# A change to a kernel

A Trainium2 kernel in raw Bass. Each change is traced through the code before it is run; then its result is given, and at the end why.

## The inputs

From the reference program:

~~~python
D_MODEL = 1024
BATCH = 1
SEQ = 512
DEPTH = 2
D_MIX = D_MODEL
D_LRU = D_MIX // 2
H_LRU = 8
LRU_BLK = D_LRU // H_LRU
CONV_W = 4
LRU_C = 8.0
D_NSA = D_MIX - D_LRU
HEAD_DIM = 64
N_HEADS = D_NSA // HEAD_DIM
N_KV = 2
GROUP = N_HEADS // N_KV
KV_W = N_KV * HEAD_DIM
CMP_LEN = 32
CMP_STRIDE = 16
CMP_HID = 256
SLC_BLK = 64
SLC_TOPK = 16
WINDOW = 512
WIN_QBLK = 128
SLC_QBLK = 64
ROPE_THETA = 10000.0
EPS = 1e-6
NEG = -1e30
FORCE_BONUS = 1e4
SCALE = HEAD_DIM ** -0.5
D_IN = 2 * D_LRU + 2 * D_NSA + 6 * KV_W + 3 * N_HEADS
kernel_name = 'hymba_griffin_nsa_hybrid'
F32 = jnp.float32
_drawn_inputs = setup_inputs
def setup_inputs(seed: int = 0) -> dict:
    key = jax.random.key(seed)
    ks = jax.random.split(key, 20)
    nrm = lambda k, shape, scale: jax.random.normal(k, shape, dtype=F32) * scale
    u = jax.random.uniform(ks[7], (DEPTH, D_LRU), dtype=F32, minval=0.9, maxval=0.999)
    a0 = u ** (1.0 / LRU_C)
    return {
        'x': nrm(ks[0], (BATCH, SEQ, D_MODEL), 1.0),
        'norm_g': 1.0 + nrm(ks[1], (DEPTH, D_MODEL), 0.02),
        'w_in': nrm(ks[2], (DEPTH, D_MODEL, D_IN), D_MODEL ** -0.5),
        'conv_w': nrm(ks[3], (DEPTH, CONV_W, D_LRU), CONV_W ** -0.5),
        'conv_b': nrm(ks[4], (DEPTH, D_LRU), 0.02),
        'lru_wa': nrm(ks[5], (DEPTH, H_LRU, LRU_BLK, LRU_BLK), LRU_BLK ** -0.5),
        'lru_ba': nrm(ks[6], (DEPTH, D_LRU), 0.02),
        'lru_wi': nrm(ks[8], (DEPTH, H_LRU, LRU_BLK, LRU_BLK), LRU_BLK ** -0.5),
        'lru_bi': nrm(ks[9], (DEPTH, D_LRU), 0.02),
        'lru_lambda': jnp.log(a0) - jnp.log1p(-a0),
        'cmp_pos_k': nrm(ks[10], (DEPTH, CMP_LEN, HEAD_DIM), 0.1),
        'cmp_pos_v': nrm(ks[11], (DEPTH, CMP_LEN, HEAD_DIM), 0.1),
        'cmp_k_w1': nrm(ks[12], (DEPTH, CMP_LEN * HEAD_DIM, CMP_HID), (CMP_LEN * HEAD_DIM) ** -0.5),
        'cmp_k_w2': nrm(ks[13], (DEPTH, CMP_HID, HEAD_DIM), CMP_HID ** -0.5),
        'cmp_v_w1': nrm(ks[14], (DEPTH, CMP_LEN * HEAD_DIM, CMP_HID), (CMP_LEN * HEAD_DIM) ** -0.5),
        'cmp_v_w2': nrm(ks[15], (DEPTH, CMP_HID, HEAD_DIM), CMP_HID ** -0.5),
        'w_out': nrm(ks[16], (DEPTH, D_MIX, D_MODEL), D_MIX ** -0.5),
        'final_g': 1.0 + nrm(ks[17], (D_MODEL,), 0.02),
    }
def setup_inputs(seed=0):
    import zlib
    import numpy as np
    out = dict(_drawn_inputs(seed))
    spreads = {}
    factors = {'norm_g': 4.944,
     'lru_ba': 8.0,
     'lru_bi': 8.0,
     'cmp_pos_k': 8.0,
     'cmp_pos_v': 3.366,
     'final_g': 2.875}
    for name, (base, spread) in spreads.items():
        noise = np.random.default_rng([zlib.crc32(name.encode()), seed]).standard_normal(out[name].shape)
        drawn = base * np.exp(spread * noise) if base else spread * noise
        out[name] = __import__('jax').numpy.asarray(drawn.astype(out[name].dtype))
    for name, factor in factors.items():
        out[name] = (out[name] * factor).astype(out[name].dtype)
    return out
~~~

## The kernel

This version passes the check below. Parts that the changes do not touch are left out, as marked.

~~~python
from contextlib import ExitStack
import numpy as np
import concourse.bass as bass
from concourse import mybir
F32, F32R, BF16 = mybir.dt.float32, mybir.dt.float32r, mybir.dt.bfloat16
ALU, ACT, AX = mybir.AluOpType, mybir.ActivationFunctionType, mybir.AxisListType
P = 128
D_MODEL, SEQ, DEPTH = 1024, 512, 2
D_LRU = D_NSA = 512
LRU_BLK, CONV_W = 64, 4
HD, N_KV, GROUP = 64, 2, 4
CMP_LEN, CMP_STRIDE, CMP_HID = 32, 16, 256
EPS, BIG = 1e-6, 1e30
KT = D_MODEL // P
TT = SEQ // P
CT = D_LRU // P
NC = SEQ // CMP_STRIDE - CMP_LEN // CMP_STRIDE + 1
NPAIR = CMP_LEN // 2
NBLK = N_KV * NC
NCOL = NBLK + 2
HT = CMP_HID // P
COL_U, COL_GL, COL_Q, COL_GN = 0, 512, 1024, 1536
COL_KC, COL_VC, COL_KS, COL_VS, COL_KW, COL_VW, COL_GATE = 2048, 2176, 2304, 2432, 2560, 2688, 2816
N_GATE, GATE_COLS = 24, 32
PG, PFG, PCW, PCB, PBA, PBI, PLAM, NPAR = 0, 16, 24, 56, 64, 72, 80, 88
N_STAGE, N_RING, N_PT, N_E, N_SWP = 4, 3, 3, 6, 2
N_PAIR_COL = 2 * P
FIRST_PIECES = (5, 6)
ROUND_PIECES = ((3,) * 4 + (2,) * 14 + (1,) * 6, (4,) * 4 + (3,) * 12 + (2,) * 8)
SECOND_PIECES, ROUND_AHEAD, TILE_GAP = 2, 2, 12
X_AHEAD, X_ON_ACT, N_WARM = 3, (3, 5, 7), 20
FIRST, SECOND, LAST = "kc", "vc", "vw"
GROUPS = [(0, 0), (0, 1), (0, 2), (1, 2), (1, 0), (1, 1), (2, 0), (2, 2), (2, 1), (3, 2), (3, 0), (3, 1)]
def group_order(i):
    return [group for group in GROUPS if group[0] == i]
def group_end(key):
    if key[0] == "C":
        return (key[1], 2) if key[2] == 1 else None
    return key[1:3] if key[3:] == (1, key[1]) else None
def probs_before(i, b, pair):
    if i == 0:
        return []
    if i == 1 or (i, b) == (2, 0):
        return [(i - 1, 0, pair), (i - 1, 1, pair)]
    return [(i, 0, pair)] if b else [(i - 1, 1, pair)]
def score_steps():
    steps = []
    for i in range(TT):
        heads = [(pair, r) for pair in range(2) for r in range(2)]
        if i < 2:
            n = 2 - i
            steps += [(i, (0, 1), tuple(heads[at:at + n])) for at in range(0, 4, n)]
        else:
            steps += [(i, (b,), (head,)) for b in range(2) for head in heads]
    return steps
def parts(step):
    return [(b, *head) for head in step[2] for b in step[1]]
def exp_parts(step, n):
    if len(step[1]) == 1:
        return [(0, n)]
    return [(at, g) for at, part in enumerate(parts(step)) if part[0] == n for g in range(N_KV)]
# ... lines 62 to 71 left out
            tiles = [("P", i, b, pair, k) for pair in range(2) for k in range(i + 1)]
# ... lines 73 to 84 left out
        for st in pieces[taken:taken + n]:
# ... lines 86 to 97 left out
        def put(st):
            nonlocal silus
            out.append(st)
            if st[0] == "SG":
                silus += 1
        def finish(n, i):
            due.setdefault(n, []).append(("Y", l, i))
            due.setdefault(n + 2, []).append(("YH", l, "n", i))
            due.setdefault(n + 5, []).append(("YL", l, "n", i))
# ... lines 107 to 144 left out
    turned = {key[1:4]: n for n, tiles in enumerate(rounds) for key in tiles if key[0] == "P"}
    def score(n):
        if not ahead:
            return []
        if any(turned[unit] > n for b, pair, _ in parts(ahead[0]) for unit in probs_before(ahead[0][0], b, pair)):
            return []
        return [ahead.pop(0)]
    def exps(step):
        return [("EX", l, step, n) for n in range(2)]
# ... lines 154 to 167 left out
        due_coefs += [key[1:3] for key in tiles if key[0] == "P" and key[3:] == (1 if key[1] else 0, 0)]
# ... lines 169 to 176 left out
def schedule():
    s = []
    for l in range(DEPTH):
        def z(name, early=()):
            if early:
                s.extend([("ZP", l, name, 0, KT // 2), *((st[0], l, *st[1:]) for st in early), ("ZP", l, name, KT // 2, KT)])
            else:
                s.append(("ZP", l, name, 0, KT))
            s.extend([("Z", l, name), ("HI", l)])
        def c1(kv, *parts):
            s.extend(("C1", l, kv, part) for part in parts)
        def add(*steps):
            s.extend((st[0], l, *st[1:]) for st in steps)
        if l == 0:
            add(*(("XT", m) for m in range(X_AHEAD)))
            for k in range(KT + 4):
                if k + X_AHEAD < KT:
                    add(("XT", k + X_AHEAD))
                if k < KT:
                    add(("ZP", "kc", k, k + 1))
                if k >= 4:
                    add(("ZP", "vc", k - 4, k - 3))
                if k == KT + 1:
                    add(("PAR",))
            add(("Z", "kc"), ("HI",), ("Z", "vc"), ("HI",), ("LO",), ("LO",))
            z("u0", (("RB",),))
            add(("EV", "kc"), ("EV", "vc"), ("FLAT", 0), ("SOFT0",), ("EV", "u0"), ("LO",), ("CONV", 0), ("SOFT1",))
        else:
            z("kc")
            add(("SS",), ("LO",))
# ... lines 207 to 260 left out
def stem(name):
    return name.rstrip("0123")
def ends_chunk(st):
    return st[0] in ("Z", "ON") or (st[0] == "F" and st[2] == KT - 1)
def chunk_of(st):
    return st[1] if st[0] == "F" else st
class Plan:
    def __init__(self, sched):
        self.split = []
# ... lines 270 to 272 left out
        for st in sched:
# ... lines 274 to 309 left out
        for at, st in enumerate(sched):
# ... lines 311 to 352 left out
    def pieces(key):
        if key[0] in ("ON", "OT"):
            return 2
        return 2 if key[0] == "Z" and stem(key[2]) in ("q", "gn") else 1
    @staticmethod
    def z_keys(key):
        return [key] if key[0] == "Z" else [(key[0], key[1], 2 * key[2] + mm) for mm in range(2)]
    @staticmethod
    def use(uses, key, who, banks):
        def last(bank):
            return max((n for n, u in enumerate(uses) if u[2] == bank), default=-1)
        bank = min(range(banks), key=last)
        uses.append((key, who, bank, last(bank)))
    def freed(self, uses, n):
        who = uses[n][1]
        return who, sum(u[1] == who for u in uses[:n + 1])
def hybrid_trunk(nc, x, norm_g, w_in, conv_w, conv_b, lru_wa, lru_ba, lru_wi, lru_bi, lru_lambda,
# ... lines 370 to 372 left out
    plan = Plan(sched)
# ... lines 374 to 376 left out
    with ctx:
        def sb(name, shape, dt=F32):
            return ctx.enter_context(nc.sbuf_tensor(name, shape, dt))
        def sem(name):
            return ctx.enter_context(nc.semaphore(name))
        def psum(name, n):
            return [ctx.enter_context(nc.psum_tensor(f"{name}{k}", [P, SEQ], F32)) for k in range(n)]
        xT = sb("xT", [P, KT, SEQ])
        h_hi, h_lo = sb("h_hi", [P, KT, SEQ], F32R), sb("h_lo", [P, KT, SEQ], F32R)
        y_hi, y_lo = sb("y_hi", [P, CT, SEQ], F32R), sb("y_lo", [P, CT, SEQ], F32R)
        stage = sb("stage", [P, N_STAGE, KT * P])
        w_hi, w_lo = sb("w_hi", [P, N_RING, KT * P], F32R), sb("w_lo", [P, N_RING, KT * P], F32R)
# ... lines 389 to 395 left out
        ident, ones = sb("ident", [P, P]), sb("ones", [P, P])
        ident_b, causal_b = sb("ident_b", [P, 2, P], BF16), sb("causal_b", [P, 2, P], BF16)
        E = sb("E", [P, N_E, SEQ])
# ... lines 399 to 405 left out
        par, posT = sb("par", [P, NPAR]), sb("posT", [P, 2, DEPTH, NPAIR])
# ... lines 407 to 422 left out
        x_tok = probs[:, :, :].rearrange("p (t a) n -> p t (a n)", t=TT)
# ... lines 424 to 426 left out
        UC, A = [probs[:, 0, :], probs[:, 1, :]], [probs[:, 2, :], probs[:, 3, :]]
        M, IU = [probs[:, 4, :], probs[:, 5, :]], [probs[:, 6, :], probs[:, 7, :]]
        THR, THI, TH, SQ = (probsT[:, n, :] for n in range(4))
        wide_c = probsT[:, N_PT, :]
        yn_hi, yn_lo = q_st[:, 0:GROUP, :], q_st[:, GROUP:2 * GROUP, :]
        z_ps, s_ps, t_ps = psum("z_ps", 2), psum("s_ps", 2), psum("t_ps", 2)
        (o_ps,), (a_ps,) = psum("o_ps", 1), psum("a_ps", 1)
        x_banks = [*t_ps, s_ps[0]]
        o_banks, z_banks, aux_banks = [o_ps, a_ps], [*z_ps, o_ps], [a_ps, s_ps[1]]
        x_in = [sem(f"x_in{c}") for c in range(TT)]
        norm_in, par_in, tab_in, small_in = sem("norm_in"), sem("par_in"), sem("tab_in"), sem("small_in")
        x_turned, x_copied, x_copied_act, x_squared, x_mean = sem("x_turned"), sem("x_copied"), sem("x_copied_act"), sem("x_squared"), sem("x_mean")
        staged = [sem(f"staged{k}") for k in range(N_STAGE)]
        stored = sem("stored")
        hi_split, lo_dve, cmp_used = sem("hi_split"), sem("lo_dve"), sem("cmp_used")
        z_full, z_dve = sem("z_full"), sem("z_dve")
        gates_full, gates_read = sem("gates_full"), sem("gates_read")
        a_full, a_dve, a_act = sem("a_full"), sem("a_dve"), sem("a_act")
        s_full, t_full = sem("s_full"), sem("t_full")
        dve_link, pool_link = sem("dve_link"), sem("pool_link")
        first_consts = sem("first_consts")
        consts, lam_ok, exp_lam, lru_par = sem("consts"), sem("lam_ok"), sem("exp_lam"), sem("lru_par")
        x_new, h_hi_ok, h_lo_ok = sem("x_new"), sem("h_hi_ok"), sem("h_lo_ok")
# ... lines 450 to 463 left out
        N_CONST = 7
        def wait_x(eng, m):
            on_act = sum(k in X_ON_ACT for k in range(m + 1))
            if m in X_ON_ACT:
                eng.wait_ge(x_copied_act, on_act)
            else:
                eng.wait_ge(x_copied, m + 1 - on_act)
        def wait_z(eng, key):
            before = plan.z[z_no[key]][3]
            if before >= 0:
                who, count = plan.freed(plan.z, before)
                eng.wait_ge(z_free[who], count)
        def wait_aux(eng, key):
            before = plan.aux[aux_no[key]][3]
            if before >= 0:
                who, count = plan.freed(plan.aux, before)
                eng.wait_ge(a_free[who], count)
        def z_bank(key):
            return z_banks[plan.z[z_no[key]][2]]
        def aux_bank(key):
            return aux_banks[plan.aux[aux_no[key]][2]]
        def e_slot(key):
            return E[:, e_no[key] % N_E, :]
        def stage_of(key):
            return stage[:, load_no[key] % N_STAGE, :]
        def gate_part(key):
            return stage_of(key)[:, 0:KT * GATE_COLS].rearrange("p (k n) -> p k n", k=KT)
        def hi_count(n):
            return sum(key[2] != "gate" for key in plan.split[:n + 1])
        def split_into(n):
            key, slot = plan.split[n], n % N_RING
            if key[0] == "OT":
                return [h[:, 2 * key[2]:2 * key[2] + 2, :].rearrange("p a n -> p (a n)") for h in (h_hi, h_lo)]
            return [w_hi[:, slot, :], w_lo[:, slot, :]]
        def fin_half(t, c):
            return xT[:, c * CT:(c + 1) * CT, t * P:(t + 1) * P]
        def out_half(t, c):
            return out[0][t * P:(t + 1) * P, c * SEQ:(c + 1) * SEQ].rearrange("p (m j) -> p m j", j=P)
        def per_layer(things, l):
            return len(things) // DEPTH * l
        def wait_low(eng, n):
            eng.wait_ge(lo_dve, n + 1)
        def prob_cols(i, b):
            return b * (i + 1) * P if i < 2 else 0
        def wait_turned(eng, key):
            d = data_no[key]
            eng.wait_ge(pt_dve if d % 2 else pt_act, d // 2 + 1)
        def wait_turn_bank(eng, n):
            if n >= 2:
                old = plan.turns[n - 2]
                if old[1] == "B":
                    eng.wait_ge(spread_ok, plan.coef_no[(old[0], old[2], old[3])] + 1)
                else:
                    wait_turned(eng, old)
        def o_bank(l, i, b):
            return o_banks[group_no[(l, i, b)] % 2]
        def flat_in(eng, l, kv, g):
            name, c = ("kc", "vc")[kv], 2 * l + kv
            eng.wait_ge(z_dve, plan.freed(plan.z, z_no[("Z", l, name)])[1])
            if c >= 1:
                eng.wait_ge(a_full, aux_no[("C1", (c - 1) // 2, (c - 1) % 2)] + 1)
            if kv == 0 and l >= 1:
                eng.wait_ge(t_full, per_layer(plan.turns, l))
            tokens = e_slot((l, name))[g * HD:(g + 1) * HD, :].rearrange("p (c j h) -> p h j c", j=NPAIR // 2, h=2)
            for h in range(2):
# ... lines 529 to 535 left out
        def x_part(eng, c):
            cols = slice(c * 2 * P, (c + 1) * 2 * P)
            eng.dma_start(x_tok[:, :, cols], x[0].rearrange("(t p) n -> p t n", p=P)[:, :, cols]).then_inc(x_in[c], 16)
        def chunk_done(n):
            return z_no[plan.z_keys(plan.split[n])[-1]] + 1
        block = ctx.enter_context(nc.Block())
        @block.sync
        def _(sync):
            def load(n):
                key = plan.loads[n]
                if n >= N_STAGE:
                    old = plan.loads[n - N_STAGE]
                    if old[0] == "C1":
                        if old[3] == 3:
                            sync.wait_ge(a_full, aux_no[old[:3]] + 1)
                        else:
                            sync.wait_ge(cmp_used, 3 * (2 * old[1] + old[2]) + old[3] + 1)
                    else:
                        sync.wait_ge(hi_split, hi_count(split_no[old]))
                        wait_low(sync, split_no[old])
                slot, done = stage_of(key), staged[n % N_STAGE]
                if key[0] == "C1":
                    _, l, kv, c = key
                    w = (cmp_k_w1, cmp_v_w1)[kv][l]
                    sync.dma_start(slot.rearrange("p (j n) -> p j n", j=4),
                                   w[c * 4 * P:(c + 1) * 4 * P, :].rearrange("(j p) n -> p j n", p=P)).then_inc(done, 16)
                    return
                if key[0] == "OT":
                    _, l, r = key
                    for g in range(N_KV):
                        at = D_LRU + (g * GROUP + r) * HD
                        sync.dma_start(slot[g * HD:(g + 1) * HD, :], w_out[l][at:at + HD, :]).then_inc(done, 16)
                    return
                dst = slot.rearrange("p (k n) -> p k n", k=KT)
                if key[0] in ("OL", "ON"):
                    _, l, j = key
                    dst2 = slot.rearrange("p (k n) -> p k n", k=CT)
                    cols = w_out[l][:, j * 2 * P:(j + 1) * 2 * P]
                    if key[0] == "OL":
                        sync.dma_start(dst2, cols[0:D_LRU, :].rearrange("(k p) n -> p k n", p=P)).then_inc(done, 16)
                        return
                    for g in range(N_KV):
                        sync.dma_start(dst2[g * HD:(g + 1) * HD, :, :],
                                       cols[D_LRU + g * GROUP * HD:D_LRU + (g + 1) * GROUP * HD, :]
                                       .rearrange("(r d) n -> d r n", d=HD)).then_inc(done, 16)
                    return
                _, l, name = key
                w = w_in[l].rearrange("(k p) n -> p k n", p=P)
                if stem(name) in ("q", "gn"):
                    at = (COL_Q if stem(name) == "q" else COL_GN) + int(name[-1]) * HD
                    for g in range(N_KV):
                        src = w[:, :, at + g * GROUP * HD:at + g * GROUP * HD + HD]
                        sync.dma_start(dst[:, :, g * HD:(g + 1) * HD], src).then_inc(done, 16)
                elif name == "gate":
                    sync.dma_start(gate_part(key),
                                   w[:, :, COL_GATE + N_GATE - GATE_COLS:COL_GATE + N_GATE]).then_inc(done, 16)
                else:
                    at = {"u": COL_U, "gl": COL_GL, "kc": COL_KC, "vc": COL_VC, "ks": COL_KS, "vs": COL_VS,
                          "kw": COL_KW, "vw": COL_VW}[stem(name)]
                    at += int(name[-1]) * P if name[-1].isdigit() else 0
                    sync.dma_start(dst, w[:, :, at:at + P]).then_inc(done, 16)
            def small_weights(l):
                if l == 0:
                    sync.wait_ge(consts, N_CONST)
                else:
                    sync.wait_ge(gates_full, 2 * CT * l)
                    sync.wait_ge(a_dve, plan.freed(plan.aux, aux_no[("HID", l - 1, 1)])[1])
                for ab, w in enumerate((lru_wa, lru_wi)):
                    for h in range(2):
                        at = (ab ^ h) * LRU_BLK
                        sync.dma_start(w_gates[h * HD:(h + 1) * HD, :, at:at + LRU_BLK],
                                       w[l].rearrange("(t h) i j -> h i t j", h=2)[h]).then_inc(small_in, 16)
                for kv, w in enumerate((cmp_k_w2, cmp_v_w2)):
                    sync.dma_start(w2[:, kv, :, :], w[l].rearrange("(m p) d -> p m d", p=P)).then_inc(small_in, 16)
            x_part(sync, 0)
            load(0)
            x_part(sync, 2)
            load(1)
            load(2)
            for at, src in ((PFG, final_g.rearrange("(m p) -> m p", p=P)),
                            (PCW, conv_w.rearrange("l j (t p) -> (l j t) p", p=P)),
                            (PCB, conv_b.rearrange("l (t p) -> (l t) p", p=P)),
                            (PBA, lru_ba.rearrange("l (t p) -> (l t) p", p=P)),
                            (PLAM, lru_lambda.rearrange("l (t p) -> (l t) p", p=P))):
                sync.dma_start(par_row[at:at + src.shape[0], :], src).then_inc(par_in, 16)
            for h in range(2):
                sync.dma_start(par_row[PBI:PLAM, (1 - h) * LRU_BLK:(2 - h) * LRU_BLK],
# ... lines 623 to 627 left out
            load(3)
            sync.dma_start(cosT[:, :], rope_cos).then_inc(tab_in, 16)
            for a in range(4):
                sync.dma_start(sinT[32 * a:32 * a + 32, :], rope_sin[32 * (a ^ 1):32 * (a ^ 1) + 32, :]).then_inc(tab_in, 16)
            small_weights(0)
            for n in range(N_STAGE, len(plan.loads)):
                load(n)
                if plan.loads[n][0] == "OL" and plan.loads[n][2] == 0 and plan.loads[n][1] + 1 < DEPTH:
                    small_weights(plan.loads[n][1] + 1)
            sync.wait_ge(rot_ok, len(plan.rope))
            for c, tab in enumerate((cosT, sinT)):
                sync.dma_start(tab[:, :], final_g[c * SEQ:(c + 1) * SEQ].partition_broadcast(P)).then_inc(fin_g, 16)
            for t in range(TT):
                for c, done in enumerate((fin_act, fin_dve)):
# ... lines 642 to 646 left out
        def _(pool):
            links = [0]
            def link(ins):
                links[0] += 1
                ins.then_inc(pool_link, 1)
                pool.wait_ge(pool_link, links[0])
# ... lines 653 to 682 left out
            def add_square(tag, m):
                n = tag * KT + m
                pool.wait_ge(squared, n + 1)
                if m == 0:
                    pool.tensor_copy(sq_acc, sq_tmp).then_inc(sq_added, 1)
                else:
                    pool.wait_ge(sq_added, n)
                    pool.tensor_tensor(sq_acc, sq_acc, sq_tmp, ALU.add).then_inc(sq_added, 1)
            def root(tag):
                if tag < 0:
                    pool.wait_ge(x_mean, 1)
                else:
                    pool.wait_ge(a_dve, plan.freed(plan.aux, aux_no[("ss", tag)])[1])
                pool.tensor_tensor(rt[:, :], ms[:, :], mhalf[:, :], ALU.pow).then_inc(root_ok, 1)
            root(-1)
            for st in sched:
                kind = st[0]
                if kind == "ON":
                    for m in (2 * st[2], 2 * st[2] + 1):
                        add_square(st[1], m)
                elif kind == "NORM":
# ... lines 704 to 720 left out
        def _(act):
            def split_hi(n):
                key = plan.split[n]
                if key[2] == "gate":
                    return
                act.wait_ge(staged[load_no[key] % N_STAGE], plan.staged_at[key])
                if key[0] == "OT":
                    act.wait_ge(z_full, z_no[("Z", key[1], f"gn{GROUP - 1}")] + 1)
                elif n >= N_RING:
                    act.wait_ge(z_full, chunk_done(n - N_RING))
                act.activation(split_into(n)[0], stage_of(key), ACT.Copy).then_inc(hi_split, 1)
            def norm_tile(tag, m):
                n = tag * KT + m
                if tag + 1 < DEPTH:
                    col = PG + KT + n
                    act.activation(h_hi[:, m, :], xT[:, m, :], ACT.Copy, scale=par[:, col:col + 1]).then_inc(h_hi_ok, 1)
                if n >= 1:
                    act.wait_ge(sq_added, n)
                act.activation(sq_tmp, xT[:, m, :], ACT.Square).then_inc(squared, 1)
            def rstd_in(tag):
                act.wait_ge(a_full, aux_no[("rb", tag)] + 1)
                act.activation(rstd[:, :], aux_bank(("rb", tag))[:, :], ACT.Copy).then_inc(a_act, 1)
            def evicted(l, name):
                act.wait_ge(z_dve, plan.freed(plan.z, z_no[("Z", l, name)])[1])
            act.dma_start(par_row[PG:PG + DEPTH * KT, :], norm_g.rearrange("l (m p) -> (l m) p", p=P)).then_inc(norm_in, 16)
            x_part(act, 1)
            x_part(act, 3)
            act.wait_ge(first_consts, 1)
            act.activation(table[:, :], ones[:, 0:1], ACT.Copy)
            act.wait_ge(a_dve, 1)
            def x_squares(t):
                act.activation(dump[t].rearrange("p a n -> p (a n)"), x_tok[:, t, :], ACT.Square,
                               accum_out=x_sq[:, t:t + 1]).then_inc(x_squared, 1)
            for m in range(KT):
                if m in X_ON_ACT:
                    act.wait_ge(x_turned, m + 1)
                    act.activation(xT[:, m, :], x_banks[m % X_AHEAD][:, :], ACT.Copy).then_inc(x_copied_act, 1)
                wait_x(act, m)
                act.activation(h_hi[:, m, :], xT[:, m, :], ACT.Copy, scale=par[:, PG + m:PG + m + 1]).then_inc(h_hi_ok, 1)
                if m in (1, 4):
                    split_hi(m // 4)
            for c in range(TT):
                act.wait_ge(x_in[c], 16)
            x_squares(0)
            x_squares(1)
            split_hi(2)
            x_squares(2)
            x_squares(3)
            split = N_RING
            for st in sched:
                kind = st[0]
                if kind == "ON":
                    act.wait_ge(x_new, KT * st[1] + 2 * st[2] + 1)
                    norm_tile(st[1], 2 * st[2])
# ... lines 775 to 779 left out
                if kind == "SOFT0":
                    act.wait_ge(lam_ok, 1)
                    act.activation(soft[:, 2, :], soft[:, 1, :], ACT.Exp, scale=-1.0).then_inc(exp_lam, 1)
                if kind == "TANH":
                    _, l, name = st
                    evicted(l, name)
                    act.activation(silu_g[:, int(name[-1]), :], e_slot((l, name)), ACT.Tanh, scale=0.5).then_inc(gate_tanh, 1)
                elif kind == "GATES":
                    _, l, t = st
# ... lines 789 to 791 left out
                    for h in range(2):
                        act.wait_ge(gates_full, 2 * n + h + 1)
                        for ab, (dst, bias) in enumerate(((THR, hba), (THI, hbi))):
                            of = slice((ab ^ h) * LRU_BLK, ((ab ^ h) + 1) * LRU_BLK)
                            act.activation(dst[h * LRU_BLK:(h + 1) * LRU_BLK, :], t_ps[h][of, :], ACT.Tanh, bias=bias[of, n:n + 1],
                                           scale=0.5).then_inc(gates_read, 1)
                    act.wait_ge(gates_read, 4 * n + 4)
                    if n == 0:
# ... lines 800 to 904 left out
                elif kind == "FSCALE":
                    t = st[2]
                    act.wait_ge(fin_root, t + 1)
                    act.wait_ge(fin_read, 2 * t + 1)
                    act.activation(fin_half(t, 0), fin_half(t, 0), ACT.Copy, scale=fin_rt[:, t:t + 1]).then_inc(fin_act, 1)
                    if t == TT - 1:
                        act.wait_ge(fin_act, TT)
                        act.dma_start(out_half(t, 0), fin_half(t, 0)).then_inc(stored, 16)
        @block.vector
        def _(dve):
            links = [0]
            def link(ins):
                links[0] += 1
                ins.then_inc(dve_link, 1)
                dve.wait_ge(dve_link, links[0])
            def square_mean(t):
                dve.wait_ge(fin_squared, 2 * t + 2)
                dve.scalar_tensor_tensor(out=fin_ms[:, t:t + 1], in0=fin_sq[:, t, 0:1], scalar=EPS, in1=fin_sq[:, t, 1:2],
                                         op0=ALU.add, op1=ALU.add).then_inc(fin_mean, 1)
            def h_low(tag, m):
                n = (tag + 1) * KT + m
                dve.wait_ge(h_hi_ok, n + 1)
                dve.scalar_tensor_tensor(out=h_lo[:, m, :], in0=xT[:, m, :], scalar=par[:, PG + n:PG + n + 1],
                                         in1=h_hi[:, m, :].bitcast(F32), op0=ALU.mult, op1=ALU.subtract).then_inc(h_lo_ok, 1)
            def split_lo(n):
                key = plan.split[n]
                if key[2] == "gate":
                    dve.wait_ge(staged[load_no[key] % N_STAGE], plan.staged_at[key])
                    if key[1] >= 1:
                        dve.wait_ge(z_full, z_no[("Z", key[1] - 1, "gate")] + 1)
                    scale = par[:, PG + KT * key[1]:PG + KT * (key[1] + 1)].rearrange("p (k a) -> p k a", a=1)
                    dve.tensor_tensor(gate_w[:, :, :], gate_part(key), scale.to_broadcast([P, KT, GATE_COLS]),
                                      ALU.mult).then_inc(lo_dve, 1)
                    return
                dve.wait_ge(hi_split, hi_count(n))
                hi, lo = split_into(n)
                dve.tensor_tensor(lo, stage_of(plan.split[n]), hi.bitcast(F32), ALU.subtract).then_inc(lo_dve, 1)
            def mean_square(tag):
                dve.wait_ge(a_full, aux_no[("ss", tag)] + 1)
                dve.tensor_scalar(ms[:, :], aux_bank(("ss", tag))[:, 0:TT], 1.0 / D_MODEL, EPS, ALU.mult, ALU.add).then_inc(a_dve, 1)
            def diagonal(tag):
                dve.wait_ge(root_ok, tag + 2)
                for t in range(TT):
                    ins = dve.tensor_scalar(diag[:, t * P:(t + 1) * P], ident[:, :], rt[:, t:t + 1], None, ALU.mult)
                ins.then_inc(diag_ok, 1)
# ... lines 950 to 985 left out
            def lambda_in():
                dve.wait_ge(a_dve, 3)
                dve.tensor_scalar(hba[:, :], par[:, PBA:PBA + 8], 0.5, None, ALU.mult)
                dve.tensor_scalar(hbi[:, :], par[:, PBI:PBI + 8], 0.5, None, ALU.mult)
                link(dve.tensor_scalar(LG, lam, -1.0, None, ALU.mult))
                dve.tensor_tensor(soft[:, 1, :], lam, LG, ALU.max).then_inc(lam_ok, 1)
# ... lines 992 to 1003 left out
                link(dve.scalar_tensor_tensor(out=LG, in0=RC, scalar=2.0, in1=LG, op0=ALU.mult, op1=ALU.add))
                dve.tensor_scalar(nsp[:, :], LG, -4.0, None, ALU.mult)
                link(dve.tensor_scalar(psp[:, :], LG, 4.0, None, ALU.mult))
                dve.tensor_copy(soft[:, 1, :], psp[:, :]).then_inc(lru_par, 1)
            def x_copy(m):
                dve.wait_ge(x_turned, m + 1)
                dve.tensor_copy(xT[:, m, :], x_banks[m % X_AHEAD][:, :]).then_inc(x_copied, 1)
            dve.wait_ge(a_full, aux_no["norm"] + 1)
            dve.tensor_copy(par[:, 0:DEPTH * KT], aux_bank("norm")[:, 0:DEPTH * KT]).then_inc(a_dve, 1)
            dve.wait_ge(a_dve, 1)
            x_copy(0)
            for m in range(1, KT):
                if m not in X_ON_ACT:
                    x_copy(m)
                h_low(-1, m - 1)
                if m in (1, 5):
                    split_lo(m // 4)
            h_low(-1, KT - 1)
            split_lo(2)
            dve.wait_ge(x_squared, TT)
            dve.tensor_scalar(ms[:, :], x_sq[:, :], 1.0 / D_MODEL, EPS, ALU.mult, ALU.add).then_inc(x_mean, 1)
            diagonal(-1)
            dve.wait_ge(a_full, aux_no["params"] + 1)
            dve.tensor_copy(par[:, DEPTH * KT:NPAR], aux_bank("params")[:, DEPTH * KT:NPAR]).then_inc(a_dve, 1)
            dve.wait_ge(a_full, aux_no["pos"] + 1)
            dve.tensor_copy(posT[:, :, :, :], aux_bank("pos")[:, 0:2 * DEPTH * NPAIR]
# ... lines 1030 to 1032 left out
            def spread(v):
                return v[:, :, :].rearrange("p i (h a) -> p (i h) a", a=1).to_broadcast([P, TT * 8, NC])
            for st in sched:
                kind = st[0]
                if kind == "ON":
                    _, l, j = st
                    for m in (2 * j, 2 * j + 1):
                        key = ("ON", l, m)
                        dve.wait_ge(z_full, z_no[key] + 1)
                        dve.wait_ge(z_dve, plan.freed(plan.z, z_no[("OL", l, m)])[1])
                        dve.tensor_tensor(xT[:, m, :], xT[:, m, :], z_bank(key)[:, :], ALU.add).then_inc(x_new, 1)
                        if l + 1 < DEPTH and m % 2 == 0:
                            h_low(l, m)
# ... lines 1046 to 1068 left out
                    def tap(j):
                        c = PCW + (CONV_W * l + j) * CT + t
                        return upad[:, j:j + SEQ], par[:, c:c + 1]
# ... lines 1072 to 1242 left out
                elif kind == "OLE":
                    key = ("OL", *st[1:])
                    dve.wait_ge(z_full, z_no[key] + 1)
                    dve.tensor_tensor(xT[:, st[2], :], xT[:, st[2], :], z_bank(key)[:, :], ALU.add).then_inc(z_dve, 1)
                elif kind == "NORM":
                    mean_square(st[1])
# ... lines 1249 to 1265 left out
                    dve.tensor_scalar(fin_half(t, 1), fin_half(t, 1), fin_rt[:, t:t + 1], None, ALU.mult).then_inc(fin_dve, 1)
        @block.tensor
        def _(pe):
            def z_piece(key, p):
                n = split_no[key]
                slot, l = n % N_RING, key[1]
                if p == 0:
                    pe.wait_ge(hi_split, hi_count(n))
                    wait_low(pe, n)
                if key[0] == "Z":
                    out, at, k, first, last = key, p * P, p, p == 0, p == KT - 1
                    x_hi, x_lo = h_hi[:, k, :], h_lo[:, k, :]
                    if key[2] == FIRST:
                        if l >= 1 and p == 0:
                            pe.wait_ge(o_done, per_layer(plan.groups, l))
                        pe.wait_ge(h_lo_ok, KT * l + k + 1)
                else:
                    mm, k = divmod(p, CT)
                    out, at, first, last = (key[0], l, 2 * key[2] + mm), 2 * P * k + P * mm, k == 0, k == CT - 1
                    hi, lo = (yn_hi, yn_lo) if key[0] == "ON" else (y_hi, y_lo)
                    x_hi, x_lo = hi[:, k, :], lo[:, k, :]
                if first:
                    wait_z(pe, out)
                bank = z_bank(out)[:, :]
                pe.matmul(bank, w_hi[:, slot, at:at + P], x_hi, start=first, stop=False)
                pe.matmul(bank, w_hi[:, slot, at:at + P], x_lo, start=False, stop=False)
                ins = pe.matmul(bank, w_lo[:, slot, at:at + P], x_hi, start=False, stop=last)
                if last:
                    ins.then_inc(z_full, 1)
            def gate_chunk(key):
                n = split_no[key]
                bank = z_bank(key)
                wait_low(pe, n)
                wait_z(pe, key)
                for step in range(KT // 4):
                    for j in range(4):
                        k = 4 * step + j
                        ins = pe.matmul(bank[j * GATE_COLS:(j + 1) * GATE_COLS, :], gate_w[:, k, :], xT[:, k, :],
                                        start=(step == 0), stop=(step == KT // 4 - 1), skip_group_check=True)
                ins.then_inc(z_full, 1)
# ... lines 1306 to 1324 left out
            def sum_squares(tag):
                wait_aux(pe, ("ss", tag))
                pe.wait_ge(o_done, per_layer(plan.groups, tag + 1))
                pe.wait_ge(exp_ok, plan.exps[per_layer(plan.steps, tag + 1)])
                pe.wait_ge(sq_added, KT * (tag + 1))
                for t in range(TT):
                    ins = pe.matmul(aux_bank(("ss", tag))[:, t:t + 1], sq_acc[:, t * P:(t + 1) * P], ones[:, 0:1], start=True, stop=True)
                ins.then_inc(a_full, 1)
            def spread_rstd(tag):
                wait_aux(pe, ("rb", tag))
                pe.wait_ge(diag_ok, tag + 2)
                pe.matmul(aux_bank(("rb", tag))[:, :], ones[:, :], diag, start=True, stop=True).then_inc(a_full, 1)
# ... lines 1337 to 1410 left out
                                    probsT[0:rows, d % N_PT, g * 2 * P:(g + 1) * 2 * P],
                                    start=first, stop=last, skip_group_check=True)
                ins.then_inc(pv_done, 1)
            def turn_x(m):
                if m % 2 == 0:
                    pe.wait_ge(x_in[m // 2], 16)
                if m >= X_AHEAD:
                    wait_x(pe, m - X_AHEAD)
                for t in range(TT):
                    ins = pe.transpose(x_banks[m % X_AHEAD][:, t * P:(t + 1) * P], x_tok[:, t, m * P:(m + 1) * P], ident[:, :])
                ins.then_inc(x_turned, 1)
            def turn_params():
                pe.wait_ge(par_in, 16 * 9)
                pe.transpose(aux_bank("params")[:, 0:NPAR], par_row[0:NPAR, :], ident[0:NPAR, 0:NPAR]).then_inc(a_full, 1)
                wait_aux(pe, "pos")
                n_pos = 2 * DEPTH * NPAIR
                pe.transpose(aux_bank("pos")[:, 0:n_pos], pos_row[0:n_pos, :], ident[0:n_pos, 0:n_pos]).then_inc(a_full, 1)
            n_norm = DEPTH * KT
            pe.wait_ge(first_consts, 1)
            for _ in range(N_WARM):
                pe.transpose(o_ps[:, 0:P], ident[:, :], ident[:, :])
            pe.wait_ge(norm_in, 16)
            pe.transpose(aux_bank("norm")[:, 0:n_norm], par_row[0:n_norm, :], ident[0:n_norm, 0:n_norm]).then_inc(a_full, 1)
            for st in sched:
                kind = st[0]
                if kind == "ZP" and st[2] == "gate":
                    gate_chunk(("Z", *st[1:3]))
# ... lines 1438 to 1441 left out
                    if st[2] == 0:
                        pe.wait_ge(ynsa_lo, TT * (st[1] + 1))
                    for k in range(KT):
                        z_piece(st, k)
                elif kind == "XT":
                    turn_x(st[2])
                elif kind == "PAR":
                    turn_params()
                elif kind == "SS":
                    sum_squares(st[1] - 1)
                elif kind == "RB":
                    spread_rstd(st[1] - 1)
                elif kind == "G":
                    out_piece(*st[1:])
                elif kind == "GATES":
# ... lines 1457 to 1461 left out
                    for h in range(2):
                        if n >= 1:
                            pe.wait_ge(gates_read, 4 * n - 2 + 2 * h)
                        rows = slice(h * LRU_BLK, (h + 1) * LRU_BLK)
                        pe.matmul(t_ps[h][:, :], w_gates[rows, t, :], UC[t % 2][rows, :], start=True, stop=True).then_inc(gates_full, 1)
                elif kind == "C1":
                    _, l, kv, part = st
# ... lines 1469 to 1472 left out
                    bank = aux_bank(("C1", l, kv))
                    pe.wait_ge(staged[load_no[st] % N_STAGE], plan.staged_at[st])
                    w1 = stage_of(st).rearrange("p (j n) -> p j n", j=4)
                    for j in range(4):
# ... lines 1477 to 1536 left out
_INS = ["x", "norm_g", "w_in", "conv_w", "conv_b", "lru_wa", "lru_ba", "lru_wi", "lru_bi", "lru_lambda",
        "cmp_pos_k", "cmp_pos_v", "cmp_k_w1", "cmp_k_w2", "cmp_v_w1", "cmp_v_w2", "w_out", "final_g"]
def rope_tables():
    inv = np.float32(1.0) / np.float32(10000.0) ** (np.arange(0, HD, 2, dtype=np.float32) / np.float32(HD))
    ang = (np.arange(SEQ, dtype=np.float32)[:, None] * inv[None, :].astype(np.float32)).astype(np.float32)
    c, s = np.cos(ang).T.astype(np.float32), np.sin(ang).T.astype(np.float32)
    return np.ascontiguousarray(np.concatenate([c] * 4)), np.ascontiguousarray(np.concatenate([s, -s] * 2))
def kernel(**inputs):
    import concourse.bacc as bacc
    from concourse.bass_utils import run_bass_kernel_spmd
    nc = bacc.Bacc("TRN2", target_bir_lowering=False, num_devices=1)
    arrays, args = {}, []
    named = [(name, np.ascontiguousarray(inputs[name])) for name in _INS]
    for name, a in [*named, *zip(("rope_cos", "rope_sin"), rope_tables())]:
        arrays[f"in_{name}"] = a
        args.append(nc.dram_tensor(f"in_{name}", a.shape, mybir.dt.from_np(a.dtype), kind="ExternalInput").ap())
    args.append(nc.dram_tensor("out", (1, SEQ, D_MODEL), F32, kind="ExternalOutput").ap())
    hybrid_trunk(nc, *args)
    return run_bass_kernel_spmd(nc, [arrays], core_ids=[0]).results[0]["out"]
~~~

## The check

Each version is built for the chip and then run in the instruction-level simulator with its race detector on. The run must end, and the outputs must be finite and agree with the reference within bounds. A version can fail by a data race, a semaphore race, a deadlock, NaN or inf, wrong values, a read of memory that it has not written, or a refusal by the build. The simulator fills memory that was never written with NaN and refuses most reads of bytes that still belong to an earlier tile.

## Change 1, to the kernel above

~~~diff
--- before.py
+++ after.py
@@ -28,7 +28,8 @@
 FIRST_PIECES = (5, 6)
 ROUND_PIECES = ((3,) * 4 + (2,) * 14 + (1,) * 6, (4,) * 4 + (3,) * 12 + (2,) * 8)
 SECOND_PIECES, ROUND_AHEAD, TILE_GAP = 2, 2, 12
-X_AHEAD, X_ON_ACT, N_WARM = 3, (3, 5, 7), 20
+X_ON_ACT, N_WARM, N_IDLE = (3, 5, 7), 10, 6
+HALF = KT * P // 2
 FIRST, SECOND, LAST = "kc", "vc", "vw"
 GROUPS = [(0, 0), (0, 1), (0, 2), (1, 2), (1, 0), (1, 1), (2, 0), (2, 2), (2, 1), (3, 2), (3, 0), (3, 1)]
 def group_order(i):
@@ -188,16 +189,8 @@
         def add(*steps):
             s.extend((st[0], l, *st[1:]) for st in steps)
         if l == 0:
-            add(*(("XT", m) for m in range(X_AHEAD)))
-            for k in range(KT + 4):
-                if k + X_AHEAD < KT:
-                    add(("XT", k + X_AHEAD))
-                if k < KT:
-                    add(("ZP", "kc", k, k + 1))
-                if k >= 4:
-                    add(("ZP", "vc", k - 4, k - 3))
-                if k == KT + 1:
-                    add(("PAR",))
+            add(("XT", 0), ("XT", 1), ("IDLE", N_IDLE), ("XT", 2), ("XT", 3), ("ZP", "kc", 0, 3), ("XT", 4), ("XT", 5), ("ZP", "kc", 3, 4),
+                ("XT", 6), ("XT", 7), ("ZP", "kc", 4, KT), ("ZP", "vc", 0, 3), ("PAR",), ("ZP", "vc", 3, KT))
             add(("Z", "kc"), ("HI",), ("Z", "vc"), ("HI",), ("LO",), ("LO",))
             z("u0", (("RB",),))
             add(("EV", "kc"), ("EV", "vc"), ("FLAT", 0), ("SOFT0",), ("EV", "u0"), ("LO",), ("CONV", 0), ("SOFT1",))
@@ -431,13 +424,14 @@
         yn_hi, yn_lo = q_st[:, 0:GROUP, :], q_st[:, GROUP:2 * GROUP, :]
         z_ps, s_ps, t_ps = psum("z_ps", 2), psum("s_ps", 2), psum("t_ps", 2)
         (o_ps,), (a_ps,) = psum("o_ps", 1), psum("a_ps", 1)
-        x_banks = [*t_ps, s_ps[0]]
+        x_banks = [*t_ps, s_ps[0], o_ps]
         o_banks, z_banks, aux_banks = [o_ps, a_ps], [*z_ps, o_ps], [a_ps, s_ps[1]]
         x_in = [sem(f"x_in{c}") for c in range(TT)]
         norm_in, par_in, tab_in, small_in = sem("norm_in"), sem("par_in"), sem("tab_in"), sem("small_in")
         x_turned, x_copied, x_copied_act, x_squared, x_mean = sem("x_turned"), sem("x_copied"), sem("x_copied_act"), sem("x_squared"), sem("x_mean")
         staged = [sem(f"staged{k}") for k in range(N_STAGE)]
         stored = sem("stored")
+        first_w, first_hi, lo_pool = sem("first_w"), sem("first_hi"), sem("lo_pool")
         hi_split, lo_dve, cmp_used = sem("hi_split"), sem("lo_dve"), sem("cmp_used")
         z_full, z_dve = sem("z_full"), sem("z_dve")
         gates_full, gates_read = sem("gates_full"), sem("gates_read")
@@ -503,6 +497,8 @@
             return len(things) // DEPTH * l
         def wait_low(eng, n):
             eng.wait_ge(lo_dve, n + 1)
+            if n < 2:
+                eng.wait_ge(lo_pool, n + 1)
         def prob_cols(i, b):
             return b * (i + 1) * P if i < 2 else 0
         def wait_turned(eng, key):
@@ -608,7 +604,9 @@
                 for kv, w in enumerate((cmp_k_w2, cmp_v_w2)):
                     sync.dma_start(w2[:, kv, :, :], w[l].rearrange("(m p) d -> p m d", p=P)).then_inc(small_in, 16)
             x_part(sync, 0)
-            load(0)
+            for half, done in enumerate((first_w, staged[0])):
+                sync.dma_start(stage[:, 0, half * HALF:(half + 1) * HALF].rearrange("p (k n) -> p k n", k=KT // 2),
+                               w_in[0].rearrange("(k p) n -> p k n", p=P)[:, half * KT // 2:(half + 1) * KT // 2, COL_KC:COL_KC + P]).then_inc(done, 16)
             x_part(sync, 2)
             load(1)
             load(2)
@@ -694,6 +692,10 @@
                 else:
                     pool.wait_ge(a_dve, plan.freed(plan.aux, aux_no[("ss", tag)])[1])
                 pool.tensor_tensor(rt[:, :], ms[:, :], mhalf[:, :], ALU.pow).then_inc(root_ok, 1)
+            for n in range(2):
+                hi, lo = split_into(n)
+                pool.wait_ge(hi_split, n + 1)
+                pool.tensor_tensor(lo[:, HALF:], stage_of(plan.split[n])[:, HALF:], hi[:, HALF:].bitcast(F32), ALU.subtract).then_inc(lo_pool, 1)
             root(-1)
             for st in sched:
                 kind = st[0]
@@ -751,21 +753,30 @@
             def x_squares(t):
                 act.activation(dump[t].rearrange("p a n -> p (a n)"), x_tok[:, t, :], ACT.Square,
                                accum_out=x_sq[:, t:t + 1]).then_inc(x_squared, 1)
-            for m in range(KT):
+            def x_hi(m):
+                act.wait_ge(x_turned, m + 1)
+                src = x_banks[m % 4][:, :]
                 if m in X_ON_ACT:
-                    act.wait_ge(x_turned, m + 1)
-                    act.activation(xT[:, m, :], x_banks[m % X_AHEAD][:, :], ACT.Copy).then_inc(x_copied_act, 1)
-                wait_x(act, m)
-                act.activation(h_hi[:, m, :], xT[:, m, :], ACT.Copy, scale=par[:, PG + m:PG + m + 1]).then_inc(h_hi_ok, 1)
-                if m in (1, 4):
-                    split_hi(m // 4)
+                    act.activation(xT[:, m, :], src, ACT.Copy).then_inc(x_copied_act, 1)
+                    wait_x(act, m)
+                    src = xT[:, m, :]
+                act.activation(h_hi[:, m, :], src, ACT.Copy, scale=par[:, PG + m:PG + m + 1]).then_inc(h_hi_ok, 1)
+            x_hi(0)
+            x_hi(1)
+            act.wait_ge(first_w, 16)
+            act.activation(w_hi[:, 0, 0:HALF], stage[:, 0, 0:HALF], ACT.Copy).then_inc(first_hi, 1)
+            x_hi(2)
+            x_hi(3)
+            act.wait_ge(staged[0], 16)
+            act.activation(w_hi[:, 0, HALF:], stage[:, 0, HALF:], ACT.Copy).then_inc(hi_split, 1)
+            for m in range(4, KT):
+                x_hi(m)
+            split_hi(1)
+            split_hi(2)
             for c in range(TT):
                 act.wait_ge(x_in[c], 16)
-            x_squares(0)
-            x_squares(1)
-            split_hi(2)
-            x_squares(2)
-            x_squares(3)
+            for t in range(TT):
+                x_squares(t)
             split = N_RING
             for st in sched:
                 kind = st[0]
@@ -924,6 +935,8 @@
             def h_low(tag, m):
                 n = (tag + 1) * KT + m
                 dve.wait_ge(h_hi_ok, n + 1)
+                if tag < 0:
+                    wait_x(dve, m)
                 dve.scalar_tensor_tensor(out=h_lo[:, m, :], in0=xT[:, m, :], scalar=par[:, PG + n:PG + n + 1],
                                          in1=h_hi[:, m, :].bitcast(F32), op0=ALU.mult, op1=ALU.subtract).then_inc(h_lo_ok, 1)
             def split_lo(n):
@@ -1007,18 +1020,30 @@
                 dve.tensor_copy(soft[:, 1, :], psp[:, :]).then_inc(lru_par, 1)
             def x_copy(m):
                 dve.wait_ge(x_turned, m + 1)
-                dve.tensor_copy(xT[:, m, :], x_banks[m % X_AHEAD][:, :]).then_inc(x_copied, 1)
+                dve.tensor_copy(xT[:, m, :], x_banks[m % 4][:, :]).then_inc(x_copied, 1)
             dve.wait_ge(a_full, aux_no["norm"] + 1)
             dve.tensor_copy(par[:, 0:DEPTH * KT], aux_bank("norm")[:, 0:DEPTH * KT]).then_inc(a_dve, 1)
             dve.wait_ge(a_dve, 1)
+            def split_lo_half(n):
+                hi, lo = split_into(n)
+                dve.tensor_tensor(lo[:, 0:HALF], stage_of(plan.split[n])[:, 0:HALF], hi[:, 0:HALF].bitcast(F32), ALU.subtract).then_inc(lo_dve, 1)
             x_copy(0)
-            for m in range(1, KT):
-                if m not in X_ON_ACT:
-                    x_copy(m)
-                h_low(-1, m - 1)
-                if m in (1, 5):
-                    split_lo(m // 4)
-            h_low(-1, KT - 1)
+            h_low(-1, 0)
+            x_copy(1)
+            dve.wait_ge(first_hi, 1)
+            split_lo_half(0)
+            h_low(-1, 1)
+            x_copy(2)
+            h_low(-1, 2)
+            h_low(-1, 3)
+            x_copy(4)
+            h_low(-1, 4)
+            x_copy(6)
+            h_low(-1, 5)
+            h_low(-1, 6)
+            h_low(-1, 7)
+            dve.wait_ge(hi_split, 2)
+            split_lo_half(1)
             split_lo(2)
             dve.wait_ge(x_squared, TT)
             dve.tensor_scalar(ms[:, :], x_sq[:, :], 1.0 / D_MODEL, EPS, ALU.mult, ALU.add).then_inc(x_mean, 1)
@@ -1269,7 +1294,14 @@
             def z_piece(key, p):
                 n = split_no[key]
                 slot, l = n % N_RING, key[1]
-                if p == 0:
+                if n < 2:
+                    if p == 0:
+                        pe.wait_ge(*((first_hi, 1) if n == 0 else (hi_split, 2)))
+                        pe.wait_ge(lo_dve, n + 1)
+                    elif p == KT // 2:
+                        pe.wait_ge(hi_split, n + 1)
+                        pe.wait_ge(lo_pool, n + 1)
+                elif p == 0:
                     pe.wait_ge(hi_split, hi_count(n))
                     wait_low(pe, n)
                 if key[0] == "Z":
@@ -1414,10 +1446,11 @@
             def turn_x(m):
                 if m % 2 == 0:
                     pe.wait_ge(x_in[m // 2], 16)
-                if m >= X_AHEAD:
-                    wait_x(pe, m - X_AHEAD)
+                if m >= 4:
+                    wait_x(pe, m - 4)
+                    pe.wait_ge(h_hi_ok, m - 3)
                 for t in range(TT):
-                    ins = pe.transpose(x_banks[m % X_AHEAD][:, t * P:(t + 1) * P], x_tok[:, t, m * P:(m + 1) * P], ident[:, :])
+                    ins = pe.transpose(x_banks[m % 4][:, t * P:(t + 1) * P], x_tok[:, t, m * P:(m + 1) * P], ident[:, :])
                 ins.then_inc(x_turned, 1)
             def turn_params():
                 pe.wait_ge(par_in, 16 * 9)
@@ -1427,8 +1460,10 @@
                 pe.transpose(aux_bank("pos")[:, 0:n_pos], pos_row[0:n_pos, :], ident[0:n_pos, 0:n_pos]).then_inc(a_full, 1)
             n_norm = DEPTH * KT
             pe.wait_ge(first_consts, 1)
-            for _ in range(N_WARM):
-                pe.transpose(o_ps[:, 0:P], ident[:, :], ident[:, :])
+            def idle(n):
+                for _ in range(n):
+                    pe.transpose(z_ps[1][:, 0:P], ident[:, :], ident[:, :])
+            idle(N_WARM)
             pe.wait_ge(norm_in, 16)
             pe.transpose(aux_bank("norm")[:, 0:n_norm], par_row[0:n_norm, :], ident[0:n_norm, 0:n_norm]).then_inc(a_full, 1)
             for st in sched:
@@ -1445,6 +1480,8 @@
                         z_piece(st, k)
                 elif kind == "XT":
                     turn_x(st[2])
+                elif kind == "IDLE":
+                    idle(st[2])
                 elif kind == "PAR":
                     turn_params()
                 elif kind == "SS":
~~~

### Trace

1. The diff, hunk by hunk.
- Constants: `X_AHEAD` goes; `N_WARM` is 10, `N_IDLE` 6, `HALF` 512.
- `schedule`: new order of `XT`, `IDLE`, `ZP kc`, `ZP vc`, `PAR`.
- `x_banks` gains `o_ps`; the bank index becomes `m % 4`.
- New semaphores `first_w`, `first_hi`, `lo_pool`. `wait_low` also waits on `lo_pool` for n < 2.
- SP: `load(0)` becomes two half DMAs.
- Pool: two half subtractions into `w_lo` slots 0 and 1, before `root(-1)`.
- ACT: `x_hi` reads PSUM directly for m outside `X_ON_ACT`; split 0 is done in halves; the squares move after `split_hi(2)`.
- DVE: `h_low` gains `wait_x`, `split_lo_half` is new, and the sequence is unrolled.
- PE: waits in `z_piece`, waits in `turn_x`, idle transposes on `z_ps[1]`.

2. Schedule coverage. `XT` runs 0..7 once each. `ZP kc` covers 0-3, 3-4, 4-8, and `ZP vc` covers 0-3, 3-8. Each has all eight k in ascending order, so start falls at p=0 and stop at p=7. `z()` already emits multi-k ranges such as `0, KT // 2`. `("IDLE", 0, 6)` gives `idle(6)`. How `Plan.__init__` treats an unknown kind is left out; `("XT", 0, m)` has the same form. kc still precedes vc in first appearance.

3. Bank assignment. `use` picks the least recently used bank: kc takes `z_ps[0]`, vc `z_ps[1]`, u0 `o_ps`, all with before = -1 and no wait. Do idle transposes damage vc? They all precede vc's first matmul in PE order, and that matmul has start=True. PE matmuls complete in program order, as the Trainium skill's TensorE page states. kc accumulates in a different bank. No damage.

4. Can u0 overwrite `o_ps` while m=7 is being read from it? m=3 and m=7 use bank 3, and both are in `X_ON_ACT`, so only the ACT copy reads them; `h_hi` then reads `xT`. PE passes kc k=7 only after `h_lo_ok >= 8`. DVE increments that after `wait_x(dve, 7)`, which is `x_copied_act >= 3`. The read is finished before u0.

5. Reuse of banks by `turn_x`.
- m=4 overwrites bank 0: `wait_x(0)` is `x_copied >= 1`, and `h_hi_ok >= 1` covers ACT's direct read.
- m=5: `x_copied >= 2`, `h_hi_ok >= 2`.
- m=6: `x_copied >= 3`, `h_hi_ok >= 3`.
- m=7: `x_copied_act >= 1`, `h_hi_ok >= 4`.

DVE's copies run in order 0, 1, 2, 4, 6, giving counts 1..5. `wait_x(4)` asks 5-1=4 and `wait_x(6)` asks 7-2=5. Both readers are covered. Later users of `t_ps` and `s_ps[0]` come behind `h_lo_ok >= 8`, which implies every `h_hi` and every copy.

6. Two readers of one bank. `x_hi(0)` and `x_copy(0)` each wait only for `x_turned >= 1` (and both come behind the `par` copy), then read all of `t_ps[0]` from ACT and DVE. The same holds for m=1, 2, 4, 6. There is no hazard on bytes, because neither writes. The Trainium skill's PSUM page, however, says that ScalarE and VectorE reads of one bank and quadrant at once collide on the chip. So on silicon this is a genuine exposure, and nothing in the code separates the pair. Whether the simulator's detector treats two reads as a conflict is not shown. The printed old code has no such pair: ACT used to read `xT` after `wait_x`. This stays open as the chief risk.

7. Deadlock trace.
- PE turns 0..3, since none of them waits on a consumer, then kc 0..2 wants `first_hi`, `lo_dve >= 1` and `h_lo_ok >= 3`.
- ACT: `x_hi(0)`, `x_hi(1)`, `first_w`, first half, `first_hi`=1, `x_hi(2)`, `x_hi(3)`.
- DVE: copy 0, low 0, copy 1, `first_hi`, half 0 (`lo_dve`=1), low 1, copy 2, low 2, low 3. Every item needs only x_turned <= 4. PE proceeds.
- XT4 and XT5 release copy 4 and low 4; kc 3 needs `h_lo_ok >= 4`, already met; XT6 and XT7 follow. DVE's copy 6 waits for `x_turned >= 7`, which needs nothing beyond low 3. Lows 5, 6, 7 follow ACT.
- kc 4 needs `hi_split >= 1` and `lo_pool >= 1`. ACT issues the second half before `x_hi(4)`, and Pool then supplies its half.
- vc needs `hi_split >= 2` and `lo_dve >= 2`. ACT runs `split_hi(1)` after `x_hi(7)`, and DVE half 1 follows low 7. Half two needs `lo_pool >= 2`, from Pool.

No cycle appears. Pool reaches `root(-1)` afterwards, and DVE's `diagonal(-1)` waits for it only after `x_mean`.

8. Same-engine dependences. On ACT, for m=3, 5, 7, `wait_x(act, m)` sits between writing and reading `xT`. On DVE, `h_low(-1, m)` reads `xT` after `wait_x(dve, m)` even where DVE itself wrote it. This wait is needed now, since `h_hi_ok` no longer implies that `xT` exists. The gate matmuls read `xT` behind these lows.

9. Weight halves. DMA half 0 raises `first_w` by 16, half 1 raises `staged[0]` by 16. Indices: `half * KT // 2` is 0 and 4, the ends 4 and 8, and the destinations are columns 0:512 and 512:1024 of slot 0. `staged[0]` still totals 16 for load 0, so the counts of `staged_at` hold. No semaphore is shared by the two transfers in flight. ACT waits for each before reading. DVE reads `stage` and `hi` 0:512 behind `first_hi`; Pool reads 512:1024 behind `hi_split >= 1`. `w_lo` slots 0 and 1 are written by DVE and Pool on disjoint columns. PE p=0..3 reads columns 0:512 only (`at = p*P`), and p=4 adds the second pair of waits. For n=1 `split_hi(1)` writes all 1024 columns, and both consumers wait for `hi_split >= 2`.

10. Slot reuse. `load(4)` overwrites stage 0 after `hi_split >= 1`, `lo_dve >= 1` and `lo_pool >= 1`. `lo_dve` also implies `first_hi`, so both ACT reads and both subtractions are over. Load 5 uses 2 and 2 likewise. The ring: split 3 waits for kc's `z_full`, which PE raises after having waited for Pool's half, so Pool's write is ordered before the overwrite. `lo_dve` increments stay one per split: halves 0 and 1, then `split_lo(2)` gives 3.

11. Operand legality. Pool subtracts SBUF from SBUF, F32 input, F32R output, no PSUM, with the DVE's former operand types. The Trainium skill lists tensor_tensor on GpSimd; it does not say anything special of F32R output there. ACT takes PSUM F32 with a `[P,1]` scale, and `par` is ready since `act.wait_ge(a_dve, 1)` precedes it. The size per bank is unchanged at 512 fp32, and no PSUM tensor is added.

12. Moved squares and parameters. The squares read `x_tok` behind all four `x_in`, and DVE waits `x_squared >= TT` before the mean. The lines defining `dump` are left out; the squares only move later and still precede the scheduled loop. `PAR` keeps `a_full` order norm, params, pos, and DVE copies them in that order.

13. Weighing. Counts, reuse waits and progress all close. The riskiest new access is the unordered pair of reads in step 6. The bytes are protected from PE by `pe.wait_ge(h_hi_ok, m - 3)` along with `wait_x`. Only a detector that counts read against read as a bank conflict would fail it, and that would be a B. With equal data and equal arithmetic, the forecast is a pass, with that reservation.

Verdict before the run: it passes the check (chance of passing: 66 in 100).

### Result

The version failed with a data race.

~~~text
PsumBankConflict: PSUM bank conflict (core 0): Activation READ(t_ps0) and the earlier DVE READ(t_ps0) both use PSUM bank 4, partitions 0-31, and nothing orders them: the earlier instruction is DVE instruction #2 and engine Activation is only synchronized with DVE instructions through #1.
Prior Instruction I-1544 : DVE TensorCopy wait:S[x_turned]>=1 out=[dt.float32@xT_set:[[4096, 128], [1, 512]]] in=[dt.float32@t_ps0_set:[[512, 128], [1, 512]]]  update:S[x_copied]++1
Current Instruction I-504 : ACT Activation wait:S[x_turned]>=1 out=[dt.float32r@h_hi_set:[[4096, 128], [1, 512]]] in=[dt.float32@t_ps0_set:[[512, 128], [1, 512]], 0, dt.float32@par_set:[[88, 128], [1, 1]], 0] func=ActivationFunctionType.Copy  update:S[h_hi_ok]++1
~~~

## Trying a fix

Step 6 found it: after x_turned >= 1, ACT's h_hi activation and DVE's TensorCopy both read t_ps0, bank 4, unordered. Making ACT await DVE's x_copied for every m outside X_ON_ACT keeps the direct PSUM read and orders m = 0, 1, 2, 4, 6.

~~~diff
--- before.py
+++ after.py
@@ -761,4 +761,6 @@
                     wait_x(act, m)
                     src = xT[:, m, :]
+                else:
+                    wait_x(act, m)
                 act.activation(h_hi[:, m, :], src, ACT.Copy, scale=par[:, PG + m:PG + m + 1]).then_inc(h_hi_ok, 1)
             x_hi(0)
~~~

Each shared bank is now read by DVE, then by ACT, then rewritten by PE behind both counts. The new wait closes no cycle: DVE issues copy m before h_low m, and copies 0 and 1 come before its first_hi wait, copy 4 before low 4, copy 6 before low 5. The counts 1, 2, 3, 4, 5 match wait_x. The remaining risk is a fault that the early stop hid, in the halved splits or a left-out alias of dump. Chance of passing: 85 in 100.

The patched version passed the check.

The run confirms that ordering ACT's read after DVE's removes the conflict and that no hidden fault stops the check; the patched version was not run on a chip. The patch cures the fault. The rule lets the two reads of one bank and quadrant overlap in no version; here ACT's direct read waits for DVE's copy. By the code, `x_copy(m)` could instead wait for `h_hi_ok >= m + 1`, which closes no cycle; that was not run.

## Why change 1 failed

The deciding rule stands in the message and in the PSUM page: two engines on one bank and quadrant must be ordered, read against read included. Before the change, ACT read a bank only for m in `X_ON_ACT`, where DVE did not read it, and took every `h_hi` from `xT` behind `wait_x(act, m)`. A chip would probably be harmed: the page measured ScalarE-read with VectorE-read, the two streams overlapping, as raising the collision error (status 1004) on 20 of 20 executes, and says that colliding readers mostly get wrong data.

The trace in hindsight. Step 6 found the pair, the right values of m and the chip rule. Step 13 went wrong in the weighing: "Only a detector that counts read against read as a bank conflict would fail it" was treated as doubtful, and a pass was forecast. The check as printed does not say whether two reads count as a data race, but the PSUM page says that colliding reads return wrong data, "reads against reads included". With two waits on the same `x_turned` count, that should have weighed against a pass before the run.

Step 6's "There is no hazard on bytes, because neither writes" is also false on the chip, where colliding readers mostly get replaced elements. Step 13's "The bytes are protected from PE" holds, but it does not answer for the pair of ACT and DVE.

The counts in steps 5 and 7 hold. Step 8 is right that `h_low` needed `wait_x` in the failing version. In the patched version `h_hi_ok` again implies that `xT` exists, since ACT waits for the copy before every `h_hi`; the wait in `h_low` stays as a redundant one.

To carry over. When a change makes ScalarE read a PSUM bank directly instead of VectorE's SBUF copy of it, look for a semaphore that orders the two engines' reads of that bank; both waiting on the producer's count does not order them, and two unordered reads of one bank and quadrant conflict.
